# A change to a kernel

A Trainium2 kernel in raw Bass. Each change is traced through the code before it is run; then its result is given, and at the end why.

## The inputs

From the reference program:

~~~python
D_MODEL = 1024
BATCH = 1
SEQ = 256
DEPTH = 4
CHUNK = 64
N_MIXERS = 3
EPS = 1e-6
D_FF = 4 * D_MODEL
MEM_LEN = 256
X_HEADS = 4
X_HEAD_DIM = 256
X_WIDTH = X_HEADS * X_HEAD_DIM
SSM_D_INNER = 2 * D_MODEL
SSM_HEAD_DIM = 64
SSM_HEADS = SSM_D_INNER // SSM_HEAD_DIM
SSM_GROUPS = 8
SSM_HPG = SSM_HEADS // SSM_GROUPS
SSM_STATE = 128
SSM_CONV = 4
SSM_BC = SSM_GROUPS * SSM_STATE
SSM_CONV_DIM = SSM_D_INNER + 2 * SSM_BC
SSM_IN = SSM_D_INNER + SSM_CONV_DIM + SSM_HEADS + X_WIDTH
DIFF_HEADS = 8
DIFF_HEAD_DIM = 64
DIFF_V_DIM = 2 * DIFF_HEAD_DIM
DIFF_QK = DIFF_HEADS * 2 * DIFF_HEAD_DIM
DIFF_WIDTH = DIFF_HEADS * DIFF_V_DIM
DIFF_IN = 2 * DIFF_QK + DIFF_WIDTH + X_WIDTH
Q_BLOCK = 128
SGU_BLOCK = 128
SGU_GROUPS = 8
SGU_WIDTH = D_MODEL
SGU_GROUP_DIM = SGU_WIDTH // SGU_GROUPS
SGU_IN = 2 * SGU_WIDTH + X_WIDTH
N_SSM = (DEPTH + 2) // 3
N_DIFF = (DEPTH + 1) // 3
N_SGU = DEPTH // 3
kernel_name = 'hybrid_streaming_encoder_trunk'
~~~

The reference program's inputs, by name, type and shape:

~~~text
x: float32 [1, 256, 1024]
mem: float32 [1, 256, 1024]
norm_mix: float32 [4, 1024]
norm_ffn: float32 [4, 1024]
mem_norm: float32 [1024]
w_mem_kv: float32 [4, 1024, 2048]
xq_norm: float32 [4, 256]
xk_norm: float32 [4, 256]
w_ff1: float32 [4, 1024, 4096]
w_ff2: float32 [4, 4096, 1024]
w_in_ssm: float32 [2, 1024, 7200]
ssm_conv_w: float32 [2, 4, 4096]
ssm_conv_b: float32 [2, 4096]
ssm_dt_bias: float32 [2, 32]
ssm_a_log: float32 [2, 32]
ssm_d: float32 [2, 32]
ssm_gate_norm: float32 [2, 2048]
w_out_ssm: float32 [2, 3072, 1024]
w_in_diff: float32 [1, 1024, 4096]
diff_q_norm: float32 [1, 64]
diff_k_norm: float32 [1, 64]
diff_lq1: float32 [1, 64]
diff_lk1: float32 [1, 64]
diff_lq2: float32 [1, 64]
diff_lk2: float32 [1, 64]
diff_sub_norm: float32 [1, 128]
w_out_diff: float32 [1, 2048, 1024]
w_in_sgu: float32 [1, 1024, 3072]
sgu_v_norm: float32 [1, 1024]
sgu_w_s: float32 [1, 8, 128, 128]
sgu_b_s: float32 [1, 8, 128]
w_out_sgu: float32 [1, 2048, 1024]
~~~

## The kernel

This version passes the check below. Parts that the changes do not touch are left out, as marked.

~~~python
import math
from contextlib import ExitStack
import numpy as np
import concourse.bass as bass
from concourse import mybir
F32 = mybir.dt.float32
F32R = mybir.dt.float32r
I32 = mybir.dt.int32
ALU = mybir.AluOpType
ACT = mybir.ActivationFunctionType
AX = mybir.AxisListType
P = 128
D, SEQ, DEPTH, DFF = 1024, 256, 4, 4096
MEM = 256
TT = SEQ // P
XH, XD = 4, 256
DIN, SH, SG, SHD, SN, TAPS = 2048, 32, 8, 64, 128, 4
HPG = SH // SG
GW = DIN // SG
# ... lines 20 to 24 left out
COLS = 512
UK = 2
# ... lines 27 to 36 left out
_n = 0
for _name, _w in (("norm_mix", DEPTH * 8), ("norm_ffn", DEPTH * 8), ("mem_norm", 8), ("xq", DEPTH * 2), ("xk", DEPTH * 2),
                  ("conv_w", 2 * TAPS * 32), ("conv_b", 2 * 32), ("gate", 2 * 16), ("dq", 1), ("dk", 1), ("dsub", 1), ("b_s", 8)):
    PC[_name] = _n
    _n += _w
NPC = _n
RW = {"dt_bias": 0, "a_log": 64, "ssm_d": 128, "lq1": 192, "lk1": 256, "lq2": 320, "lk2": 384}
NRW = 448
CN = {"ident": 0, "upto": 128, "after": 256, "dist": 384, "sgu_mask": 384 + 384}
NCN = CN["sgu_mask"] + 128
# ... lines 47 to 54 stand in the diff
}
LATE = 2.0
class Job:
    def __init__(self, plan, banks, act, dve):
        self.banks, self.readers = banks, (act, dve)
        self.done = self.act = self.dve = 0
        self.before = []
        for b in banks:
            old = plan.last.get(b)
            if old is not None and old not in self.before:
# ... lines 65 to 67 left out
    def is_read(self):
        return self.done and (self.act or not self.readers[0]) and (self.dve or not self.readers[1])
    def finish(self, plan):
        plan.n_jobs += 1
        self.done = plan.n_jobs
# ... lines 73 to 76 left out
    def read_dve(self, plan):
        if self.readers[1]:
            plan.n_dve += 1
            self.dve = plan.n_dve
class Plan:
# ... lines 82 to 95 left out
    def step(self, kind, **kw):
        kw["kind"] = kind
        kw.setdefault("w", len(self.units))
        kw["low_later"] = self.low_later
        self.steps.append(kw)
        self.n[kind, "placed"] = self.n.get((kind, "placed"), 0) + 1
        a, d, p = COST.get(kind, (0, 0, 0))
        self.work(a, d, p)
        return kw
# ... lines 105 to 112 left out
        banks = (2 * self.pair, 2 * self.pair + 1)
        self.until(lambda: all(b not in self.last or self.last[b].is_read() for b in banks))
        return Job(self, banks, act, dve)
    def misc_job(self, act, dve, read=True):
        for _ in range(len(self.misc)):
            self.misc_at += 1
            bank = self.misc[self.misc_at % len(self.misc)]
            if bank not in self.last or self.last[bank].is_read():
                break
        job = Job(self, (bank,), act, dve)
        job.finish(self)
        if read:
            job.read_act(self)
            job.read_dve(self)
        return job
# ... lines 128 to 161 left out
    def unit(self, form, src, weight, job, first, last, part, at=None, nf=0, then=None):
# ... lines 163 to 189 left out
        job = self.misc_job(True, True)
# ... lines 191 to 229 left out
        job = self.stream_job(True, True)
        self.block("nat", src, weight, col, job, lambda: self.row_norm(job, groups, r, dst, 4 * n, gain))
    def plain(self, form, src, weight, col, evac, **kw):
        job = self.stream_job(True, False)
# ... lines 234 to 254 left out
        job = self.misc_job(True, True, read=False)
# ... lines 256 to 271 left out
        job = self.misc_job(True, True)
# ... lines 273 to 437 left out
    def ssm(self, i, l):
# ... lines 439 to 449 left out
        job = self.misc_job(False, True, read=False)
        job.done = 0
        self.n_jobs -= 1
        self.unit("dt", "hT", ("dt", l, 0), job, True, True, self.parts["hT"][3], then=lambda: self.spawn(self.dt_chain(i, l, job)))
        conv, xs_act, z_act = {}, {}, {}
        self.decay_act = None
        self.norm_ahead = True
        def silu(job, ft):
            yield 1, "conv"
            job.read_act(self)
            job.read_dve(self)
# ... lines 461 to 464 left out
            if ft < 16:
                yield 2 if ft == 4 else 1, "xs_turn"
                jobs = [self.misc_job(True, False) for _ in range(TT)]
                self.step("xs_turn", k=ft // 4, conv=conv[ft], jobs=jobs)
                xs_act[ft // 4] = jobs[-1].act
# ... lines 470 to 482 left out
        def gaps(g):
            while ("r", g) not in ready:
                yield 1
            self.step("ssd_gap", g=g, l=l, n=l * SG + g, decay=self.decay_act)
            ready["gap", g] = True
        def weighted(g):
            while g // 2 not in xs_act or ("gap", g) not in ready or (g and ("xd", g - 1) not in ready):
                yield 1
            self.step("ssd_xd", g=g, l=l, n=l * SG + g, xs=xs_act[g // 2], done_y=ready["y", g - 2] if g > 1 else 0)
            ready["xd", g] = True
        ready = {}
        def groups():
            yield from rows(0)
            self.spawn(rows(1))
# ... lines 497 to 511 stand in the diff
                    self.spawn(weighted(g + 1), 1)
                if g + 2 < SG:
                    self.spawn(rows(g + 2), 1)
# ... lines 515 to 529 stand in the diff
            self.step("yg_square", g=g, n=n)
            if g in (3, 5, 7):
                self.spawn(group_norm({3: (0, 1, 2, 3), 5: (4, 5), 7: (6, 7)}[g]), 1)
            yield 1
        def group_norm(gs):
            n = self.count("gn")
            self.step("group_r", what=SSM, n=n, first=gs[0] * TT, count=len(gs) * TT, squares=("yg_sq", l * SG + gs[-1] + 1))
            yield 2, "group_scale"
            for g in gs:
                k = self.count("mix")
                self.step("group_scale", g=g, gn=n)
                yield 1, "turn"
                self.parts["mix", g] = self.turn("mix", g, "act", (g, 8 + g), (g, 8 + g), ("gate", 16 * l + 2 * g), ("mix_new", k))
        for what, k in (("bc", 16), ("bc", 24), ("xs", 0), ("z", 0), ("xs", 1), ("bc", 20), ("z", 1), ("bc", 28), ("q", 0), ("xs", 2), ("z", 2),
# ... lines 544 to 554 left out
            elif what == "z":
                z_act[k] = self.plain("nat", "hT", w, k * COLS, "z", nb=k).act
# ... lines 557 to 567 left out
    def dt_chain(self, i, l, job):
        job.read_dve(self)
        self.step("dt", job=job)
        yield 1
        tj = self.misc_job(False, True)
        self.step("dt_turn", l=l, n=l + 1, dtT=job.dve, job=tj)
        yield 1
        self.step("dt_soft", l=l, n=l + 1, expa=self.n["expa"])
        yield 8
        job = self.misc_job(True, False)
        self.step("decay", n=l + 1, job=job)
        self.decay_act = job.act
    def diff(self, i, l):
# ... lines 581 to 587 left out
        def one(h):
# ... lines 589 to 592 left out
            jobs = [self.misc_job(False, True) for _ in range(2)]
            self.step("d_score", h=h, qk=max(self.ready["dq", h // 4], self.ready["dk", h // 4]), jobs=jobs)
            yield 1, "d_exp"
            self.step("d_exp", h=h)
# ... lines 597 to 610 left out
        def heads():
            for h in range(DH):
                while not self.turned(("dq", h // 4), ("dk", h // 4)) or h // 4 not in dv_act:
                    yield 1
                self.spawn(one(h))
                yield 4
# ... lines 617 to 645 left out
    def sgu(self, i, l):
# ... lines 647 to 666 left out
        def mixing():
            for half in range(2):
                jobs = []
                for t in range(TT):
                    jobs.append(self.misc_job(False, True))
                    self.step("sgu_mix", t=t, half=half, u_act=u_act[half], job=jobs[-1])
                    yield 1
                for m in range(2 * half, 2 * half + 2):
                    at = (2 * m, 2 * m + 1)
                    self.parts["mix", m] = self.turn("mix", m, "act", at, at, None, ("dve_free", jobs[-1].dve))
# ... lines 677 to 694 left out
def bass_trunk(nc, A, out):
# ... lines 696 to 698 left out
    with ctx:
        at = [-(-nc.sbuf_base // 64) * 64]
        def sb(name, shape, dt=F32, offset=None):
            size = -(-int(np.prod(shape[1:])) * (2 if dt == mybir.dt.bfloat16 else 4) // 32) * 32
            if offset is None:
                offset = at[0]
                at[0] += size
            return nc.alloc_sbuf_tensor_at(name, shape, dt, offset=offset)
# ... lines 707 to 724 left out
        consts = sb("consts_sb", [P, NCN])
        pc = sb("percol_sb", [P, NPC])
        o_rw = here()
        rw = sb("rows_sb", [P, NRW])
        st = sb("stats", [P, 272])
        nt = sb("nt", [P, TT, COLS])
        o_s1 = here()
        at[0] += 4096
        o_s2 = here()
# ... lines 734 to 741 stand in the diff
        assert here() <= nc.sbuf_usable_end, here() - nc.sbuf_usable_end
        bcT = sb("bcT", [P, 16, SEQ], F32, o_act)
        xs = sb("xs", [P, TT, DIN], F32, o_act + 24 * SEQ * 4)
        dqT = sb("dqT", [P, 8, SEQ], F32, o_act)
        dkT = sb("dkT", [P, 8, SEQ], F32, o_act + 8 * SEQ * 4)
        dv = sb("dv", [P, TT, D], F32, o_act + 24 * SEQ * 4)
        xp = sb("xp", [P, 2, 2 * SEQ], F32, o_hT)
        xpT = sb("xpT", [P, 2, 2 * SEQ], F32, o_hT + 4096)
        xsT = sb("xsT", [P, 4, SEQ], F32, o_s1)
        gap = [[sb("gap00", [P, HPG * P], F32, o_s2), sb("gap01", [P, HPG * P], F32, o_s2 + 2048)],
               [sb("gap10", [P, HPG * P], F32, o_act + 22 * SEQ * 4), sb("gap11", [P, HPG * P], F32, o_act + (24 + 22) * SEQ * 4)]]
        E = sb("E", [P, TT, HPG * P], F32, o_s2 + 4096)
# ... lines 754 to 775 left out
        expa, decay = stat(32), stat(64)
# ... lines 777 to 781 left out
        ps = ctx.enter_context(nc.psum_tensor("ps", [P, 8, 512], F32))
# ... lines 783 to 787 left out
        job_done, act_free, dve_free = sem("job_done"), sem("act_free"), sem("dve_free")
# ... lines 789 to 800 left out
        cs_out, gap_new, e_new, m_new, xdt_new, xw_new, yg_new, yg_sq = [sem(n) for n in ("cs_out", "gap_new", "e_new", "m_new", "xdt_new", "xw_new", "yg_new", "yg_sq")]
# ... lines 802 to 805 left out
        ready_sems = {"mem_in0": mem_in[0], "mem_in1": mem_in[1], "mem_in2": mem_in[2], "mem_in3": mem_in[3], "xn_new": xn_new, "mix_new": mix_new, "dve_free": dve_free}
        ident = consts[:, CN["ident"]:CN["ident"] + P]
        upto = consts[:, CN["upto"]:CN["upto"] + P]
        after = consts[:, CN["after"]:CN["after"] + P]
# ... lines 810 to 836 left out
        def _(sp):
# ... lines 838 to 877 left out
            sp.wait_ge(dve_free, plan.x_halves[0])
# ... lines 879 to 884 left out
        def _(pool):
# ... lines 886 to 908 left out
            def heads(a, n=HPG):
                return a.rearrange("p (h c) -> p h c", h=n)
# ... lines 911 to 923 left out
            for s in steps:
# ... lines 925 to 961 left out
                elif k == "ssd_xd":
# ... lines 963 to 965 left out
                    if s["done_y"]:
                        pool.wait_ge(job_done, s["done_y"])
# ... lines 968 to 975 left out
                elif k == "group_r":
                    pool.wait_ge({"yg_sq": yg_sq, "act_free": act_free, "sg_red": sg_red}[s["squares"][0]], s["squares"][1])
                    a, n = s["first"], s["count"]
                    rsqrt(r_y[:, a:a + n], ssy[:, a:a + n], {SSM: GW, DIFF: 2 * DHD, SGU: SGW}[s["what"]]).then_inc(gr_new, 1)
            lo_to(NU)
        @block.tensor
        def _(pe):
            def banks_free(job):
                for b in job.before:
                    if b.act:
                        pe.wait_ge(act_free, b.act)
                    if b.dve:
                        pe.wait_ge(dve_free, b.dve)
            def split(job):
                pe.wait_ge(act_free, job.act)
                pe.wait_ge(dve_free, job.dve)
# ... lines 992 to 997 left out
            for s in steps:
                k = s["kind"]
                if k == "mm":
# ... lines 1001 to 1009 left out
                    if u == 0:
                        pe.wait_ge(w_half, 1)
                        pe.wait_ge(w0_lo, 1)
                        for c in range(UK):
# ... lines 1014 to 1020 left out
                            for t in range(TT):
                                o, tok, n = ps[:, job.banks[t], :], slice(t * P, (t + 1) * P), slice(c * COLS, (c + 1) * COLS)
# ... lines 1023 to 1025 left out
                                mm = pe.matmul(o, al, w_hi_t[:, 0, n], start=False, stop=False)
                        mm.then_inc(w_used, 1)
# ... lines 1028 to 1031 left out
                    if s["form"] == "nat":
                        for t in range(TT):
                            o = ps[:, job.banks[t], :]
                            tok = slice(t * P, (t + 1) * P)
                            for c in range(UK):
# ... lines 1037 to 1040 left out
                                mm = pe.matmul(o, al, wh[:, n], start=False, stop=last and c == UK - 1)
                            if s.get("tail") and t == 0:
                                mm.then_inc(tail_done, 1)
                    elif s["form"] == "feat":
                        for c in range(UK):
                            ah, al = hi[:, s["at"][0][c], :], lo[:, s["at"][1][c], :]
                            for f in range(4):
# ... lines 1048 to 1050 left out
                                pe.matmul(o, wh[:, n], al, start=False, stop=False, skip_group_check=True)
                                mm = pe.matmul(o, wl[:, n], ah, start=False, stop=last and c == UK - 1, skip_group_check=True)
                    elif s["form"] == "wide":
                        for c in range(UK):
                            kt = s["at"][0][c]
                            for f in range(4):
                                o = ps[:, job.banks[f], :]
                                n = slice(c * COLS + f * P, c * COLS + (f + 1) * P)
                                pe.matmul(o.rearrange("p (a b) -> p a b", a=2), wh[:, n], hT2[:, :, kt, :], start=first and c == 0, stop=False,
                                          skip_group_check=True)
                        for c in range(UK):
                            kt = s["at"][0][c]
                            for f in range(4):
                                o = ps[:, job.banks[f], :]
                                n = slice(c * COLS + f * P, c * COLS + (f + 1) * P)
                                mm = pe.matmul(o[:, 0:SEQ], wl[:, n], hT2[:, 0, kt, :], start=False, stop=last and c == UK - 1,
                                               skip_group_check=True)
                    else:
                        o = ps[:, job.banks[0], 0:SEQ]
                        for kt in range(8):
                            n = slice(kt * P, (kt + 1) * P)
                            pe.matmul(o, wh[:, n], hi[:, kt, :], start=kt == 0, stop=False)
                            pe.matmul(o, wh[:, n], lo[:, kt, :], start=False, stop=False)
                            mm = pe.matmul(o, wl[:, n], hi[:, kt, :], start=False, stop=kt == 7)
                    mm.then_inc(w_used if plan.release[u][0] == "used" else job_done, 1)
                elif k == "turn":
                    banks_free(s["job"])
                    pe.wait_ge(ready_sems[s["ready"][0]], s["ready"][1])
                    src, m, b = src_view(s["src"]), s["m"], s["job"].banks[0]
                    for f in range(2):
                        for t in range(TT):
                            bf = 4 if s["src"] == "mem" and m == 0 and f else b
                            mm = pe.transpose(ps[:, bf, f * SEQ + t * P:f * SEQ + (t + 1) * P], src[:, t, (2 * m + f) * P:(2 * m + f + 1) * P], ident)
                    mm.then_inc(job_done, 1)
                    if s["src"] == "mem" and m == 0:
                        keep_busy(7)
                elif k == "nt_turn":
                    banks_free(s["job"])
                    pe.wait_ge(dve_free, s["nt"])
                    m, b = s["m"], s["job"].banks[0]
                    for f in range(2):
                        for t in range(TT):
                            mm = pe.transpose(ps[:, b, f * SEQ + t * P:f * SEQ + (t + 1) * P], nt[:, t, (2 * m + f) * P:(2 * m + f + 1) * P], ident)
                    mm.then_inc(job_done, 1)
                elif k == "dt_turn":
                    banks_free(s["job"])
                    pe.wait_ge(dve_free, s["dtT"])
                    for t in range(TT):
                        mm = pe.transpose(ps[:, s["job"].banks[0], t * SH:(t + 1) * SH], dtT[0:SH, t * P:(t + 1) * P], ident[0:SH, 0:SH])
                    mm.then_inc(job_done, 1)
                elif k == "decay":
                    banks_free(s["job"])
# ... lines 1103 to 1108 left out
                elif k == "xs_turn":
                    pe.wait_ge(conv_out, s["conv"])
                    for t, job in enumerate(s["jobs"]):
                        banks_free(job)
                        for f in range(4):
                            mm = pe.transpose(ps[:, job.banks[0], f * P:(f + 1) * P], xsT[:, f, t * P:(t + 1) * P], ident)
                        mm.then_inc(job_done, 1)
                elif k == "ssd_a":
                    g, n = s["g"], s["n"]
# ... lines 1118 to 1135 stand in the diff
                        pe.wait_ge(m_new, 2 * n + b + 1)
                        for h in range(HPG):
                            c0 = h * P - (h % 2) * SHD
# ... lines 1139 to 1149 stand in the diff
                    for m, job in enumerate(s["jobs"]):
                        banks_free(job)
                        r = slice(m * DHD, (m + 1) * DHD)
                        pe.matmul(ps[:, job.banks[0], 0:P], dqT[r, h, 0:P], dkT[r, h, 0:P], start=True, stop=True, skip_group_check=True)
                        pe.matmul(ps[:, job.banks[0], P:P + SEQ], dqT[r, h, P:2 * P], dkT[r, h, :], start=True, stop=True,
                                  skip_group_check=True).then_inc(job_done, 1)
                elif k == "d_turn":
                    h, job = s["h"], s["job"]
                    banks_free(job)
                    pe.wait_ge(d_a, h + 1)
                    a, b = dS[:, h % 2, 0, :], job.banks[0]
                    pe.transpose(ps[:, b, 0:P], a[:, 0:P], ident)
                    pe.transpose(ps[:, b, P:2 * P], a[:, P:2 * P], ident)
                    pe.transpose(ps[:, b, 2 * P:3 * P], a[:, 2 * P:3 * P], ident).then_inc(job_done, 1)
                elif k == "d_av":
                    h, job = s["h"], s["job"]
                    banks_free(job)
                    pe.wait_ge(act_free, s["dT"])
                    pe.wait_ge(act_free, s["dv"])
                    c, b = slice(h * P, (h + 1) * P), job.banks[0]
                    pe.matmul(ps[:, b, 0:P], daT[:, 0:P], dv[:, 0, c], start=True, stop=True, skip_group_check=True)
                    pe.matmul(ps[:, b, P:2 * P], daT[:, P:2 * P], dv[:, 0, c], start=True, stop=False, skip_group_check=True)
                    pe.matmul(ps[:, b, P:2 * P], daT[:, 2 * P:3 * P], dv[:, 1, c], start=False, stop=True,
                              skip_group_check=True).then_inc(job_done, 1)
                elif k == "sgu_mix":
                    t, half, job = s["t"], s["half"], s["job"]
                    banks_free(job)
                    pe.wait_ge(sg_w, 1)
                    pe.wait_ge(sg_v, 1)
                    for q in range(4):
                        g = 4 * half + q
                        mm = pe.matmul(ps[:, job.banks[0], q * P:(q + 1) * P], wsT[:, g, :],
                                       mix[:, t, D + g * P:D + (g + 1) * P], start=True, stop=True, skip_group_check=True)
                    mm.then_inc(job_done, 1)
                elif k == "x_score":
                    banks_free(s["job"])
                    pe.wait_ge(act_free, s["qk"])
                    for t in range(TT):
                        for c in range(2):
                            mm = pe.matmul(ps[:, s["job"].banks[0], t * MEM:(t + 1) * MEM], qT[:, 2 * s["h"] + c, t * P:(t + 1) * P],
                                           kT[:, 2 * s["h"] + c, :], start=c == 0, stop=c == 1, skip_group_check=True)
                    mm.then_inc(job_done, 1)
                elif k == "x_turn":
                    banks_free(s["job"])
                    pe.wait_ge(x_pn, s["n"] + 1)
                    p = xp[:, s["n"] % 2, :]
                    for c in range(2):
                        for t in range(TT):
                            mm = pe.transpose(ps[:, s["job"].banks[0], c * SEQ + t * P:c * SEQ + (t + 1) * P],
                                              p[:, t * MEM + c * P:t * MEM + (c + 1) * P], ident)
                    mm.then_inc(job_done, 1)
                elif k == "x_out":
                    banks_free(s["job"])
# ... lines 1203 to 1205 left out
                    for c in range(2):
                        for mt in range(2):
                            e0 = s["h"] * XD + c * P
                            mm = pe.matmul(ps[:, s["job"].banks[0], c * SEQ:(c + 1) * SEQ], v[:, mt, e0:e0 + P],
                                           pT[:, mt * SEQ:(mt + 1) * SEQ], start=mt == 0, stop=mt == 1, skip_group_check=True)
                    mm.then_inc(job_done, 1)
        @block.scalar
        def _(act):
# ... lines 1214 to 1219 left out
            def cast_to(n):
                while cast[0] < min(n, NU):
# ... lines 1222 to 1227 left out
                    if u == 0:
                        act.activation(w_hi_t[:, 0, COLS:UNIT], raw[:, 0, COLS:UNIT], ACT.Copy).then_inc(w_hi, 1)
                    else:
                        act.activation(w_hi_t[:, u % RING, :], raw[:, u % RING, :], ACT.Copy).then_inc(w_hi, 1)
# ... lines 1232 to 1239 left out
            act.activation(junk[:, 0:P], ident, ACT.Copy).then_inc(act_chain, 1)
# ... lines 1241 to 1243 left out
            act.activation(w_hi_t[:, 0, 0:COLS], raw[:, 0, 0:COLS], ACT.Copy).then_inc(w_half, 1)
            act.wait_ge(gain_in, 16)
            for s in steps:
# ... lines 1247 to 1260 left out
                elif k == "ssq":
# ... lines 1262 to 1265 left out
                    else:
# ... lines 1267 to 1270 left out
                        if s["x_dve"]:
                            act.wait_ge(dve_free, s["x_dve"])
# ... lines 1273 to 1279 left out
                elif k == "turn":
                    job, hi, g = s["job"], T[s["dst"]][0], gains(s)
                    b = job.banks[0]
                    act.wait_ge(job_done, job.done)
# ... lines 1284 to 1289 left out
                elif k == "nt_turn":
                    dst = {"kT": kT, "qT": qT, "dq": dqT, "dk": dkT}[s["dst"]]
                    act.wait_ge(job_done, s["job"].done)
                    if s["dst"] == "qT":
                        i = s["gain"][1]
                        for f in range(2):
                            ins = act.activation(dst[:, s["tile"] + f, :], ps[:, s["job"].banks[0], f * SEQ:(f + 1) * SEQ], ACT.Copy,
                                                 scale=gx16[:, 2 * i + f:2 * i + f + 1])
                    else:
                        ins = act.activation(dst[:, s["tile"]:s["tile"] + 2, :].rearrange("p a b -> p (a b)"), ps[:, s["job"].banks[0], :], ACT.Copy,
                                             scale=gq8 if s["dst"] == "dq" else 1.0)
                    ins.then_inc(act_free, 1)
                elif k == "norm_sq":
                    job = s["job"]
                    act.wait_ge(job_done, job.done)
                    for t in range(TT):
                        if s["groups"] == 2:
                            for q in range(2):
                                c = slice(q * SEQ, (q + 1) * SEQ)
# ... lines 1309 to 1313 left out
                elif k == "evac":
                    job, e = s["job"], s["evac"]
                    c = slice(s["nb"] * COLS, (s["nb"] + 1) * COLS)
                    dst = {"v": v, "dv": dv, "z": mix, "gelu": mix}[e]
                    f = {"v": ACT.Copy, "dv": ACT.Copy, "z": ACT.Silu, "gelu": ACT.Gelu}[e]
                    scale = scale_of(s) if e != "z" else lambda t: 1.0
                    act.wait_ge(job_done, job.done)
# ... lines 1321 to 1323 left out
                elif k == "conv":
                    job, h = s["job"], s["half"]
                    dst = xsT if s["ft"] < 16 else bcT[:, s["ft"] - 16:s["ft"] - 12, :]
                    act.wait_ge(job_done, job.done)
# ... lines 1328 to 1332 left out
                elif k == "silu":
                    dst = xsT[:, :, :] if s["ft"] < 16 else bcT[:, s["ft"] - 16:s["ft"] - 12, :]
                    act.wait_ge(dve_free, s["dve"])
# ... lines 1336 to 1339 left out
                elif k == "decay":
                    act.wait_ge(job_done, s["job"].done)
                    b = s["job"].banks[0]
                    act.activation(decay[:, :].rearrange("p (a c) -> p a c", a=2), ps[:, b, 0:P].rearrange("p (a c) -> p a c", a=2)[:, :, 0:SH], ACT.Exp)
                    act.wait_ge(setup_done, 2)
                    act.activation(cs[:, :], ps[:, b, SH:3 * SH], ACT.Copy)
                    act.activation(csT[0:TT * SH, :], ps[0:TT * SH, b, P:2 * P], ACT.Copy).then_inc(act_free, 1)
                    act.wait_ge(act_free, s["job"].act)
                    act.dma_start(cs_rows[s["n"] - 1], csT[0:TT * SH, :]).then_inc(cs_out, 16)
                elif k == "xs_turn":
                    for t, job in enumerate(s["jobs"]):
                        act.wait_ge(job_done, job.done)
                        act.activation(xs[:, t, s["k"] * COLS:(s["k"] + 1) * COLS], ps[:, job.banks[0], :], ACT.Copy).then_inc(act_free, 1)
                elif k == "ssd_a":
                    jobs = s["jobs"]
                    n = s["n"]
                    for b in range(TT):
                        if s["done_y"][b]:
# ... lines 1358 to 1369 stand in the diff
                        ins = act.activation(junk[:, 0:GW], mix[:, t, s["g"] * GW:(s["g"] + 1) * GW], ACT.Square,
                                             accum_out=ssy[:, TT * s["g"] + t:TT * s["g"] + t + 1])
                        if t == 0:
                            link(ins)
                    ins.then_inc(yg_sq, 1)
                    act.wait_ge(yg_sq, s["n"] + 1)
                elif k == "group_scale":
                    act.wait_ge(gr_new, s["gn"])
                    for t in range(TT):
                        m = mix[:, t, s["g"] * GW:(s["g"] + 1) * GW]
                        ins = act.activation(m, m, ACT.Copy, scale=r_y[:, TT * s["g"] + t:TT * s["g"] + t + 1])
                    ins.then_inc(mix_new, 1)
                elif k == "d_exp":
# ... lines 1383 to 1390 left out
                elif k == "d_turn":
                    act.wait_ge(job_done, s["job"].done)
                    act.activation(daT[:, :], ps[:, s["job"].banks[0], 0:384], ACT.Copy).then_inc(act_free, 1)
                elif k == "d_av":
                    h, job = s["h"], s["job"]
                    act.wait_ge(job_done, job.done)
                    for t in range(TT):
                        r = drs[:, 4 * (h % 2) + 2 * t:4 * (h % 2) + 2 * t + 1]
                        o = ps[:, job.banks[0], t * P:(t + 1) * P]
                        act.activation(mix[:, t, h * P:(h + 1) * P], o, ACT.Copy, scale=r)
# ... lines 1401 to 1406 left out
                elif k == "sgu_sq":
                    act.wait_ge(act_free, s["v_act"])
                    for t in range(TT):
                        c = slice(D + s["nb"] * COLS, D + (s["nb"] + 1) * COLS)
                        ins = act.activation(qT[:, 4 * s["nb"] + 2 * t:4 * s["nb"] + 2 * t + 2, :].rearrange("p a b -> p (a b)"), mix[:, t, c], ACT.Square)
                    ins.then_inc(sg_sq, 1)
                elif k == "x_exp":
                    n = s["n"]
                    act.wait_ge(dve_free, s["job"].dve)
# ... lines 1416 to 1420 left out
                elif k == "x_turn":
                    act.wait_ge(job_done, s["job"].done)
                    act.activation(xpT[:, s["n"] % 2, :], ps[:, s["job"].banks[0], :], ACT.Copy).then_inc(act_free, 1)
                elif k == "x_out":
                    act.wait_ge(job_done, s["job"].done)
                    t0 = CROSS0 + 2 * s["h"]
                    act.activation(act_hi[:, t0:t0 + 2, :].rearrange("p a b -> p (a b)"), ps[:, s["job"].banks[0], :], ACT.Copy).then_inc(act_free, 1)
                elif k == "relu2":
                    job, r = s["job"], rf[s["nf"] % 2]
                    act.wait_ge(job_done, job.done)
# ... lines 1431 to 1437 left out
                elif k == "ff_split":
                    act.wait_ge(ff_r, s["nf"])
                    t0 = 4 * s["b"] % 24
                    act.activation(act_hi[:, t0:t0 + 4, :].rearrange("p a b -> p (a b)"), rf[s["nf"] % 2][:, :], ACT.Copy).then_inc(ff_hi, 1)
            cast_to(NU)
        @block.vector
        def _(dve):
# ... lines 1445 to 1451 left out
            def heads(a, n=HPG):
                return a.rearrange("p (h c) -> p h c", h=n)
# ... lines 1454 to 1469 left out
            for s in steps:
# ... lines 1471 to 1498 left out
                elif k == "turn":
# ... lines 1500 to 1514 left out
                    ins.then_inc(dve_free, 1)
# ... lines 1516 to 1519 left out
                elif k == "norm_mul":
# ... lines 1521 to 1525 left out
                    for t in range(TT):
                        y, p = heads(nt[:, t, :], ng), heads(ps[:, job.banks[t], :], ng)
# ... lines 1528 to 1532 left out
                    ins.then_inc(dve_free, 1)
                elif k == "conv":
                    job, h = s["job"], s["half"]
                    dst = xsT if s["ft"] < 16 else bcT[:, s["ft"] - 16:s["ft"] - 12, :]
# ... lines 1537 to 1547 left out
                    if h:
                        ins.then_inc(dve_free, 1)
                elif k == "dt":
                    dve.wait_ge(job_done, s["job"].done)
                    dve.tensor_copy(dtT[0:SH, :], ps[0:SH, s["job"].banks[0], 0:SEQ]).then_inc(dve_free, 1)
                elif k == "dt_turn":
                    dve.wait_ge(rows_in, 16)
                    dve.wait_ge(job_done, s["job"].done)
                    raw_dt, acc, big = dts[0], dts[5], dts[6]
                    bias = rw[:, RW["dt_bias"] + SH * s["l"]:RW["dt_bias"] + SH * (s["l"] + 1)].unsqueeze(1).to_broadcast([P, TT, SH])
                    dve.tensor_tensor(heads(acc, TT), heads(ps[:, s["job"].banks[0], 0:2 * SH], TT), bias, ALU.add).then_inc(dve_free, 1)
                    dve.wait_ge(dve_free, s["job"].dve)
                    link(dve.tensor_scalar(big, acc, 0.0, None, ALU.max))
                    dve.scalar_tensor_tensor(out=raw_dt, in0=acc, scalar=-1.0, in1=acc, op0=ALU.mult, op1=ALU.max).then_inc(dt_abs, 1)
                elif k == "dt_soft":
# ... lines 1563 to 1565 left out
                elif k == "ssd_gap":
                    g, n = s["g"], s["n"]
                    dve.wait_ge(act_free, s["decay"])
                    dve.wait_ge(gap_in[n % 2], 32 * (n // 2 + 1))
                    for b in range(TT):
                        for h in range(HPG):
                            c, at_h = b * SH + HPG * g + h, gap[n % 2][b][:, h * P:(h + 1) * P]
                            ins = dve.tensor_scalar(at_h, at_h, cs[:, c:c + 1], 0.0, ALU.subtract, ALU.min)
                        ins.then_inc(gap_new, 1)
                elif k == "ssd_a":
                    jc = s["jobs"]["C"]
                    dve.wait_ge(job_done, jc.done)
                    dve.tensor_tensor(cbm[:, :, :], ps[:, jc.banks[0], 0:2 * P].rearrange("p (t c) -> p t c", t=TT),
                                      upto.unsqueeze(1).to_broadcast([P, TT, P]), ALU.mult).then_inc(dve_free, 1)
                elif k == "ssd_m":
                    g = s["g"]
                    dve.wait_ge(act_free, s["decay"])
                    dve.wait_ge(xdt_new, s["n"] + 1)
                    dve.tensor_tensor(heads(xw[:, :]), heads(xdt[:, g % 2, 0, :]), over(decay[:, HPG * g:HPG * (g + 1)], HPG, SHD), ALU.mult)\
                        .then_inc(xw_new, 1)
# ... lines 1586 to 1592 stand in the diff
                    for b in range(TT):
                        c = xs[:, b, g * GW:(g + 1) * GW]
                        job = jobs["Y", b]
                        dve.wait_ge(job_done, job.done)
                        y = ps[:, job.banks[0], :].rearrange("p (h c) -> p h c", h=HPG)[:, :, 0:SHD]
                        dve.tensor_tensor(heads(c), y, heads(c), ALU.add).then_inc(dve_free, 1)
                        dve.wait_ge(dve_free, job.dve)
                elif k == "ssd_o":
                    g, job = s["g"], s["job"]
                    dve.wait_ge(job_done, job.done)
                    dve.tensor_tensor(heads(yo[:, :]), heads(ps[:, job.banks[0], 0:GW]),
                                      over(decay[:, SH + HPG * g:SH + HPG * (g + 1)], HPG, SHD), ALU.mult).then_inc(dve_free, 1)
                    dve.wait_ge(dve_free, job.dve)
                    c = xs[:, 1, g * GW:(g + 1) * GW]
                    link(dve.tensor_tensor(c, c, yo[:, :], ALU.add))
                    dve.wait_ge(act_free, s["z_act"])
                    for b in range(TT):
                        c, m = xs[:, b, g * GW:(g + 1) * GW], mix[:, b, g * GW:(g + 1) * GW]
                        ins = dve.tensor_tensor(m, m, c, ALU.mult)
                    ins.then_inc(yg_new, 1)
                elif k == "o_scale":
                    dve.wait_ge(gr_new, s["gn"])
                    for t in range(TT):
                        m = heads(mix[:, t, s["half"] * COLS:(s["half"] + 1) * COLS], 4)
# ... lines 1617 to 1619 left out
                elif k == "d_score":
                    h = s["h"]
                    dve.wait_ge(consts_in, 16)
                    for m, job in enumerate(s["jobs"]):
                        dve.wait_ge(job_done, job.done)
                        ins = dve.scalar_tensor_tensor(out=dS[:, h % 2, m, :], in0=dist, scalar=2.0 ** -(h + 1), in1=ps[:, job.banks[0], 0:384],
                                                       op0=ALU.mult, op1=ALU.add)
                        ins.then_inc(dve_free, 1)
                        dve.wait_ge(dve_free, job.dve)
# ... lines 1629 to 1631 left out
                elif k == "d_norm":
# ... lines 1633 to 1643 left out
                    for t, c in ((0, slice(0, P)), (1, slice(P, 384))):
# ... lines 1645 to 1647 left out
                elif k == "sgu_mask":
                    dve.wait_ge(consts_in, 16)
                    dve.wait_ge(sg_in, 32)
                    dve.tensor_tensor(wsT[:, :, :], wsT[:, :, :], sgu_mask.unsqueeze(1).to_broadcast([P, SGG, P]), ALU.mult).then_inc(sg_w, 1)
                elif k == "sgu_red":
# ... lines 1653 to 1655 left out
                    dve.tensor_reduce(ssy[:, 8 * nb:8 * nb + 8], heads(sq, 8), AX.X, ALU.add).then_inc(sg_red, 1)
# ... lines 1657 to 1665 left out
                elif k == "sgu_mix":
                    t, half, job = s["t"], s["half"], s["job"]
                    dve.wait_ge(act_free, s["u_act"])
                    dve.wait_ge(job_done, job.done)
# ... lines 1670 to 1674 left out
                    ins.then_inc(dve_free, 1)
                elif k == "x_score":
                    n = s["n"]
                    dve.wait_ge(job_done, s["job"].done)
                    q = 2 * (n % 2)
                    dve.tensor_reduce(xnb[:, q:q + 2], ps[:, s["job"].banks[0], :].rearrange("p (t m) -> p t m", t=TT), AX.X, ALU.max,
                                      negate=True).then_inc(dve_free, 1)
# ... lines 1682 to 1692 left out
                elif k == "x_out":
                    dve.wait_ge(act_free, s["job"].act)
                    t0 = CROSS0 + 2 * s["h"]
                    dve.tensor_tensor(act_lo[:, t0:t0 + 2, :].rearrange("p a b -> p (a b)"), ps[:, s["job"].banks[0], :],
                                      act_hi[:, t0:t0 + 2, :].rearrange("p a b -> p (a b)").bitcast(F32), ALU.subtract).then_inc(dve_free, 1)
                elif k == "relu2":
# ... lines 1699 to 1705 left out
                    ins.then_inc(dve_free, 1)
                    dve.wait_ge(dve_free, job.dve)
# ... lines 1708 to 1713 left out
                elif k == "x_add":
# ... lines 1715 to 1718 left out
                    if not tail:
                        dve.wait_ge(job_done, job.done)
                    for t in range(TT):
                        if tail and t == 0:
                            dve.wait_ge(tail_done, 1)
                        elif tail:
                            dve.wait_ge(job_done, job.done)
# ... lines 1726 to 1732 left out
                    if not tail:
                        ins.then_inc(dve_free, 1)
# ... lines 1735 to 1778 left out
~~~

## The check

Each version is built for the chip and then run in the instruction-level simulator with its race detector on. The run must end, and the outputs must be finite and agree with the reference within bounds. A version can fail by a data race, a semaphore race, a deadlock, NaN or inf, wrong values, a read of memory that it has not written, or a refusal by the build. The simulator fills memory that was never written with NaN and refuses most reads of bytes that still belong to an earlier tile.

## Change 1, to the kernel above

~~~diff
--- before.py
+++ after.py
@@ -47,8 +47,8 @@
 COST = {
     "turn": (0.85, 0.9, 0.45), "nt_turn": (0.85, 0, 0.45), "norm_sq": (1.9, 0, 0), "norm_red": (0, 1.2, 0), "norm_r": (0, 0, 0), "norm_mul": (0, 1.45, 0),
     "evac": (1.2, 0, 0), "conv": (1.0, 2.7, 0), "silu": (1.1, 0, 0), "xs_turn": (1.2, 0, 0.9), "dt": (0, 0.4, 0), "dt_turn": (0.3, 0.7, 0.2),
-    "dt_soft": (0, 0.8, 0), "decay": (0.3, 0, 0.4), "ssd_gap": (0, 1.7, 0), "ssd_xd": (0, 0, 0), "ssd_a": (1.5, 0.6, 0.55), "ssd_m": (0, 1.8, 0), "ssd_b": (0.4, 0.85, 2.15),
-    "ssd_o": (0, 1.7, 0.43), "yg_square": (1.2, 0, 0), "group_scale": (0.8, 0, 0), "d_score": (0, 2.6, 1.3), "d_exp": (2.0, 0, 0), "d_norm": (0, 1.9, 0),
+    "dt_soft": (0, 0.8, 0), "decay": (0.3, 0, 0.4), "ssd_gap": (0, 1.7, 0), "ssd_xd": (0, 0, 0), "ssd_a": (1.5, 0.6, 0.65), "ssd_m": (0, 1.8, 0), "ssd_b": (0, 0.85, 2.2),
+    "ssd_o": (0, 1.7, 0), "yg_square": (1.2, 0, 0), "group_scale": (0.8, 0, 0), "d_score": (0, 2.6, 1.3), "d_exp": (2.0, 0, 0), "d_norm": (0, 1.9, 0),
     "d_turn": (0.5, 0, 0.34), "d_av": (1.2, 0, 0.64), "o_scale": (0, 1.4, 0), "x_score": (0, 0.7, 1.72), "x_exp": (1.3, 0, 0), "x_norm": (0, 0.9, 0),
     "x_turn": (0.6, 0, 0.45), "x_out": (0.6, 0.7, 1.72), "relu2": (1.3, 2.6, 0), "ff_split": (1.06, 1.23, 0), "ssq": (1.5, 0, 0), "xn": (0, 1.5, 0),
     "x_add": (0, 1.5, 0), "sgu_sq": (1.2, 0, 0), "sgu_red": (0, 1.2, 0), "sgu_scale": (0, 1.0, 0), "sgu_mix": (0, 1.0, 0.86), "sgu_mask": (0, 1.2, 0),
@@ -497,15 +497,14 @@
             yield 2
             yield from gaps(0)
             yield from weighted(0)
-            done_y = (0, 0)
+            done_y = (0, 0, 0)
             for g in range(SG):
                 n = l * SG + g
                 yield 1, "ssd_a"
                 while ("gap", g) not in ready or ("xd", g) not in ready or 16 + g // 4 * 4 not in conv or 24 + g // 4 * 4 not in conv:
                     yield 1
                 jobs = {}
-                jobs["C"] = self.misc_job(False, True)
-                jobs["B"] = self.misc_job(True, False)
+                jobs["C"] = self.misc_job(True, True)
                 self.step("ssd_a", g=g, l=l, n=n, conv=max(conv[16 + g // 4 * 4], conv[24 + g // 4 * 4]), jobs=jobs, done_y=done_y)
                 if g + 1 < SG:
                     self.spawn(gaps(g + 1))
@@ -515,15 +514,15 @@
                 yield 1, "ssd_m"
                 self.step("ssd_m", g=g, n=n, jobs=jobs, decay=self.decay_act)
                 yield 2, "ssd_b"
-                bn = jobs["B"].act
-                jobs = {q: self.misc_job(q == "H", q != "H") for q in ("H", ("Y", 0), ("Y", 1))}
-                done_y = (jobs["Y", 0].done, jobs["Y", 1].done)
+                cb10 = jobs["C"].act
+                jobs = {q: self.misc_job(False, True) for q in (("Y", 0), ("Y", 1), "O")}
+                done_y = (jobs["Y", 0].done, jobs["Y", 1].done, jobs["O"].done)
                 ready["y", g] = done_y[1]
-                self.step("ssd_b", g=g, n=n, bn=bn, jobs=jobs)
+                self.step("ssd_b", g=g, n=n, cb10=cb10, jobs=jobs)
                 yield 1, "ssd_o"
                 while g // 2 not in z_act:
                     yield 1
-                self.step("ssd_o", g=g, n=n, h_act=jobs["H"].act, z_act=z_act[g // 2], job=self.misc_job(False, True))
+                self.step("ssd_o", g=g, n=n, z_act=z_act[g // 2], job=jobs["O"])
                 self.spawn(square(g), 1)
         def square(g):
             n = l * SG + g
@@ -734,8 +733,7 @@
         at[0] += 8192
         xdt = sb("xdt", [P, 2, TT, GW])
         xw = sb("xw", [P, GW])
-        hst = xw
-        Bn = sb("Bn", [P, P])
+        cb10 = sb("cb10", [P, P])
         cbm = sb("cbm", [P, TT, P])
         yo = cbm[:, :, :].rearrange("p t c -> p (t c)")
         junk = sb("junk", [P, GW], mybir.dt.bfloat16)
@@ -1118,18 +1116,11 @@
                     jobs = s["jobs"]
                     banks_free(jobs["C"])
                     pe.wait_ge(conv_out, s["conv"])
-                    for t in range(TT):
-                        tok = slice(t * P, (t + 1) * P)
-                        mm = pe.matmul(ps[:, jobs["C"].banks[0], tok], bcT[:, g, tok], bcT[:, 8 + g, tok], start=True, stop=True, skip_group_check=True)
-                    mm.then_inc(job_done, 1)
-                    banks_free(jobs["B"])
-                    pe.transpose(ps[:, jobs["B"].banks[0], 0:P], bcT[:, g, 0:P], ident).then_inc(job_done, 1)
+                    c = jobs["C"].banks[0]
+                    pe.matmul(ps[:, c, 0:P], bcT[:, g, P:2 * P], bcT[:, 8 + g, P:2 * P], start=True, stop=True, skip_group_check=True)
+                    pe.matmul(ps[:, c, P:3 * P], bcT[:, g, 0:P], bcT[:, 8 + g, :], start=True, stop=True, skip_group_check=True).then_inc(job_done, 1)
                 elif k == "ssd_b":
                     g, n, jobs = s["g"], s["n"], s["jobs"]
-                    banks_free(jobs["H"])
-                    pe.wait_ge(xw_new, n + 1)
-                    pe.wait_ge(act_free, s["bn"])
-                    pe.matmul(ps[:, jobs["H"].banks[0], 0:GW], Bn[:, :], xw[:, :], start=True, stop=True).then_inc(job_done, 1)
                     for b in range(TT):
                         job = jobs["Y", b]
                         banks_free(job)
@@ -1139,11 +1130,10 @@
                             mm = pe.matmul(ps[:, job.banks[0], c0:c0 + P], E[:, b, h * P:(h + 1) * P],
                                            xdt[:, g % 2, b, (h // 2) * P:(h // 2 + 1) * P], start=True, stop=True, skip_group_check=True)
                         mm.then_inc(job_done, 1)
-                elif k == "ssd_o":
-                    g, job = s["g"], s["job"]
-                    banks_free(job)
-                    pe.wait_ge(act_free, s["h_act"])
-                    pe.matmul(ps[:, job.banks[0], 0:GW], bcT[:, 8 + g, P:2 * P], hst[:, :], start=True, stop=True).then_inc(job_done, 1)
+                    banks_free(jobs["O"])
+                    pe.wait_ge(xw_new, n + 1)
+                    pe.wait_ge(act_free, s["cb10"])
+                    pe.matmul(ps[:, jobs["O"].banks[0], 0:GW], cb10[:, :], xw[:, :], start=True, stop=True).then_inc(job_done, 1)
                 elif k == "d_score":
                     h = s["h"]
                     pe.wait_ge(act_free, s["qk"])
@@ -1358,12 +1348,10 @@
                             act.wait_ge(job_done, s["done_y"][b])
                         act.wait_ge(gap_new, TT * n + b + 1)
                         act.activation(E[:, b, :], gap[n % 2][b][:, :], ACT.Exp).then_inc(e_new, 1)
-                    act.wait_ge(job_done, jobs["B"].done)
-                    act.activation(Bn[:, :], ps[:, jobs["B"].banks[0], 0:P], ACT.Copy).then_inc(act_free, 1)
-                elif k == "ssd_b":
-                    job = s["jobs"]["H"]
-                    act.wait_ge(job_done, job.done)
-                    act.activation(hst[:, :], ps[:, job.banks[0], 0:GW], ACT.Copy).then_inc(act_free, 1)
+                    act.wait_ge(job_done, jobs["C"].done)
+                    if s["done_y"][2]:
+                        act.wait_ge(job_done, s["done_y"][2])
+                    act.activation(cb10[:, :], ps[:, jobs["C"].banks[0], 2 * P:3 * P], ACT.Copy).then_inc(act_free, 1)
                 elif k == "yg_square":
                     act.wait_ge(yg_new, s["n"] + 1)
                     for t in range(TT):
@@ -1586,7 +1574,7 @@
                     for b in range(TT):
                         dve.wait_ge(dve_free, s["jobs"]["C"].dve)
                         dve.wait_ge(e_new, TT * s["n"] + b + 1)
-                        dve.tensor_tensor(heads(E[:, b, :]), heads(E[:, b, :]), cbm[:, b, :].unsqueeze(1).to_broadcast([P, HPG, P]), ALU.mult)\
+                        dve.tensor_tensor(heads(E[:, b, :]), heads(E[:, b, :]), cbm[:, 1 - b, :].unsqueeze(1).to_broadcast([P, HPG, P]), ALU.mult)\
                             .then_inc(m_new, 1)
                 elif k == "ssd_b":
                     g, jobs = s["g"], s["jobs"]
~~~

### Trace

1. Hunks, in order.
 - COST: entries for `ssd_a`, `ssd_b`, `ssd_o`. These are planner weights only.
 - `groups`: `done_y` gets a third entry. Job C becomes `misc_job(True, True)` and job B goes.
 - The `ssd_b` planning: H goes. Y0, Y1 and O are created together with `misc_job(False, True)`, and `ssd_o` takes `job=jobs["O"]`.
 - SBUF: `hst` and `Bn` go, and `cb10` [128,128] takes the place of `Bn`.
 - PE `ssd_a`: two matmuls into one bank, columns 0:128 and 128:384.
 - PE `ssd_b`: the O matmul moves here from `ssd_o`, and H is gone.
 - ACT: copies `cb10` from bank C, and `ssd_b` is gone.
 - DVE `ssd_m`: index `1 - b`.

2. Algebra.
 - Before: H = Bn.T @ xw and O = C1.T @ H.
 - Now columns 0:128 hold B1.T C1, columns 128:256 hold B0.T C0, and columns 256:384 hold B0.T C1, as [s0, t1].
 - O = cb10.T @ xw sums over s0, which gives the same product.
 - DVE fills `cbm` from `ps[..., 0:2 * P]`, so slot 0 is block 1 and slot 1 is block 0. `cbm[:, 1 - b, :]` selects block 0 for b=0 and block 1 for b=1. The values agree.

3. Shapes and bits.
 - The second matmul is 256 columns wide, and column 384 fp32 is byte 1536 of a 2048-byte bank.
 - Its `start=True` clears bits in the bank. The Trainium skill (PSUM page) says the bits are cleared and not the data, and the first product is already complete with `stop=True`. Nothing is lost.
 - `cb10` has the same size as `Bn`, so space is unchanged. Its operands are fp32 SBUF, like those of `Bn`.

4. Is `cb10` written before it is read, and protected after?
 - ACT writes it with an `act_free` increment. PE waits `act_free >= s["cb10"]`, which is `jobs["C"].act`.
 - For g=1, ACT first waits `job_done >= done_y[2]`, which is O of g=0. That covers the overwrite.
 - `xw`: DVE rewrites it in `ssd_m` of g+1, after its own `ssd_o` of g waited `job_done` for O. That wait replaces the lost H dependency.

5. Does the order of `job_done` match? `misc_job` calls `finish` at once, so the numbers go Y0, Y1, O. PE increments Y0 and Y1 in the loop, then O. In `ssd_a` only C is made and only one increment is given. `act_free`: one number for C and one increment in `ssd_a`, so that is consistent.

6. Does the order of `dve_free` match?
 - `misc_job` with `read=True` also calls `read_dve`, so `plan.n_dve` advances at the `ssd_b` planning point. With n_dve = N before it, Y0 = N+1, Y1 = N+2 and O = N+3.
 - DVE gives N+1 and N+2 inside `ssd_b`. The increment for O is given only in `ssd_o`.
 - Between them stand `yield 1, "ssd_o"` and `while g // 2 not in z_act: yield 1`. Before the change the O job was created in the `ssd_o` step call itself, with no yield between number and step.
 - Jobs whose reads come late elsewhere call `read_dve` at the step, as `silu` does after its yield. The new O job breaks that pattern.

7. Can another DVE increment land in that window?
 - The other coroutines live at that time include `silu` for later conv tiles (`conv` increments `dve_free`), q norms (`norm_mul`), cross attention (`x_score`), and the mix turns from `group_norm`, spawned at g=3, 5 and 7 (`turn` increments `dve_free`).
 - There are eight windows per SSM layer over two layers. The first ones fall while bc, xs and z streams are still being placed; the middle ones, g=4 and g=5, fall while the turns of groups 0..3 run.
 - The scheduler body is left out, so the exact placement cannot be read. Sixteen windows all empty would be surprising.

8. Consequence with one step X in a window.
 - X is numbered N+4, but its increment is physically the third and raises `dve_free` to N+3.
 - DVE then reaches `ssd_o`. It writes `yo` with an increment, then runs `dve.wait_ge(dve_free, job.dve)` with job.dve = N+3. The wait is already met before `yo` is written.
 - The next instruction, `dve.tensor_tensor(c, c, yo[:, :], ALU.add)`, reads `yo` unordered with its write. The Trainium skill (VectorE page) says the DRAIN does not make a same-engine read-after-write safe, so this is a race on `yo`.
 - The next owner of O's bank also waits only for N+3, so PE may overwrite the bank before DVE reads O.

9. Could it hang instead? A waiter for X needs N+4, which only `ssd_o` supplies. If a DVE step still inside the window depends on that waiter through ACT or PE, the engines lock. With a window of about one unit the dependent step usually falls after `ssd_o`, which itself waits only on earlier PE and ACT work. A hang is possible but needs a longer chain.

10. Bank C has two readers. ACT waits `job_done` for C and then copies columns 256:384. DVE waits the same `job_done` and reads columns 0:256. Neither waits for the other. The Trainium skill (PSUM page) says ScalarE-read against VectorE-read on one bank and quadrant collides even at disjoint columns. The printed `x_out` avoids this with `dve.wait_ge(act_free, s["job"].act)`, and `ssd_a` on DVE has no such line. ACT does two Exp instructions first, which may separate them in time but does not order them. Before the change C had only the DVE reader. This is a second unordered pair, present in every group.

11. Weighing. The algebra, space, `job_done` numbering and buffer reuse close. Two ordering faults remain: the unordered ACT and DVE reads of bank C, and the early `dve_free` number of O, which voids the wait guarding `yo` and the bank's reuse. Both point to a race report. A deadlock from the same misnumbering is the runner-up. Passing would need every window to be empty and the bank sharing to go unreported.

Verdict before the run: it fails with a data race (chance of passing: 10 in 100).

### Result

The version failed with a data race.

~~~text
PsumBankConflict: PSUM bank conflict (core 0): Activation READ(ps) and the earlier DVE READ(ps) both use PSUM bank 6, partitions 0-31, and nothing orders them: the earlier instruction is DVE instruction #119 and engine Activation is only synchronized with DVE instructions through #117.
Prior Instruction I-18591 : DVE TensorTensor wait:S[job_done]>=26 out=[dt.float32@cbm_70_set:[[256, 128], [1, 256]]] in=[dt.float32@ps_set+3072:[[4096, 128], [1, 256]], dt.float32@consts_sb_62_set+128:[[896, 128], [0, 2], [1, 128]]] op=AluOpType.mult  update:S[dve_free]++1
Current Instruction I-14913 : ACT Activation wait:S[job_done]>=26 out=[dt.float32@cb10_69_set:[[128, 128], [1, 128]]] in=[dt.float32@ps_set+3328:[[4096, 128], [1, 128]], 0, 1, 0] func=ActivationFunctionType.Copy  update:S[act_free]++1
~~~

## Trying a fix

Step 10 found it: DVE #119 reads bank 6 from ps_set+3072 for cbm, ACT reads from +3328 for cb10, both after only job_done>=26, and ACT is synchronized through #117. The patch orders ACT after DVE, and numbers O at ssd_o, curing the slip of steps 6 to 8.

~~~diff
--- before.py
+++ after.py
@@ -516,12 +516,14 @@
                 yield 2, "ssd_b"
                 cb10 = jobs["C"].act
-                jobs = {q: self.misc_job(False, True) for q in (("Y", 0), ("Y", 1), "O")}
-                done_y = (jobs["Y", 0].done, jobs["Y", 1].done, jobs["O"].done)
+                jobs = {q: self.misc_job(False, True) for q in (("Y", 0), ("Y", 1))}
+                done_y = (jobs["Y", 0].done, jobs["Y", 1].done)
                 ready["y", g] = done_y[1]
-                self.step("ssd_b", g=g, n=n, cb10=cb10, jobs=jobs)
+                self.step("ssd_b", g=g, n=n, jobs=jobs)
                 yield 1, "ssd_o"
                 while g // 2 not in z_act:
                     yield 1
-                self.step("ssd_o", g=g, n=n, z_act=z_act[g // 2], job=jobs["O"])
+                job = self.misc_job(False, True)
+                done_y += (job.done,)
+                self.step("ssd_o", g=g, n=n, cb10=cb10, z_act=z_act[g // 2], job=job)
                 self.spawn(square(g), 1)
         def square(g):
@@ -1131,8 +1133,9 @@
                                            xdt[:, g % 2, b, (h // 2) * P:(h // 2 + 1) * P], start=True, stop=True, skip_group_check=True)
                         mm.then_inc(job_done, 1)
-                    banks_free(jobs["O"])
-                    pe.wait_ge(xw_new, n + 1)
+                elif k == "ssd_o":
+                    banks_free(s["job"])
+                    pe.wait_ge(xw_new, s["n"] + 1)
                     pe.wait_ge(act_free, s["cb10"])
-                    pe.matmul(ps[:, jobs["O"].banks[0], 0:GW], cb10[:, :], xw[:, :], start=True, stop=True).then_inc(job_done, 1)
+                    pe.matmul(ps[:, s["job"].banks[0], 0:GW], cb10[:, :], xw[:, :], start=True, stop=True).then_inc(job_done, 1)
                 elif k == "d_score":
                     h = s["h"]
@@ -1352,4 +1355,5 @@
                     if s["done_y"][2]:
                         act.wait_ge(job_done, s["done_y"][2])
+                    act.wait_ge(dve_free, jobs["C"].dve)
                     act.activation(cb10[:, :], ps[:, jobs["C"].banks[0], 2 * P:3 * P], ACT.Copy).then_inc(act_free, 1)
                 elif k == "yg_square":
~~~

The new ACT wait is met by the DVE cbm instruction, which waits only for job C, so no cycle forms. O is numbered with no yield before its step, and its matmul moves to ssd_o so that both job_done and dve_free keep step order; H and hst stay gone. No space is added. The remaining risk is a changed plan exposing another unordered pair or a cycle in left-out lines. Chance of passing: 88 in 100.

The patched version passed the check.

The run confirms that the two reads of bank C are ordered and that the simulator finds no fault; it was not run on a chip. The ACT wait cures the conflict. Taking O's number at `ssd_o` was not tested alone, so the need for it is unproven. It gives up the change's move of O's matmul into `ssd_b`. The `COST` entries still give PE 2.2 for `ssd_b` and 0 for `ssd_o`.

## Why change 1 failed

The deciding rule comes from the message and from the PSUM page: ScalarE and VectorE reads of one bank and quadrant collide even at disjoint columns. Before change 1, C had only the DVE reader, and ACT read B in a job of its own.

A chip is exposed too: where the reads overlap, the PSUM page gives `PSUM_COLLISION` and wrong data. Whether they overlap here is not run.

The trace in hindsight. Step 10 decided it; step 11 lists it beside the `dve_free` misnumbering. Step 6 is sound: O's number was taken before a yield and its increment came in `ssd_o`. The patched version removes this by creating O's job directly before the `ssd_o` step. Whether a DVE step ever fell in that window is not shown; step 7 rested on left-out scheduler lines and a guess. The first result settles the doubt about bank sharing only.

To carry over. When a change gives one PSUM bank and quadrant a second reading engine, check that one engine's read is ordered after the other's completion; a shared wait for the producer does not order them, and disjoint columns do not help.
